# A change to a kernel

A Trainium2 kernel in raw Bass. Each change is traced through the code before it is run; then its result is given, and at the end why.

## The inputs

From the reference program:

~~~python
D_MODEL = 1024
BATCH = 1
SEQ = 512
DEPTH = 2
BLOCK = 128
EPS = 1e-6
HEAD_DIM = 64
SB_HEADS = 8
SW_HEADS = 8
SW_KV_HEADS = 2
SW_GROUP = SW_HEADS // SW_KV_HEADS
WINDOW = 128
SB_WIDTH = SB_HEADS * HEAD_DIM
SW_Q_WIDTH = SW_HEADS * HEAD_DIM
SW_KV_WIDTH = SW_KV_HEADS * HEAD_DIM
EVEN_SPLITS = [SB_WIDTH, SB_WIDTH, SB_WIDTH, SW_Q_WIDTH, SW_KV_WIDTH, SW_KV_WIDTH]
EVEN_IN_WIDTH = sum(EVEN_SPLITS)
EVEN_OUT_WIDTH = SB_WIDTH + SW_Q_WIDTH
REL_BUCKETS = 32
REL_MAX_DIST = 128
MLA_HEADS = 16
MLA_NOPE_DIM = 64
MLA_ROPE_DIM = 32
MLA_V_DIM = 64
MLA_Q_RANK = 384
MLA_KV_RANK = 256
MLA_DOWN_WIDTH = MLA_Q_RANK + MLA_KV_RANK + MLA_ROPE_DIM
ROPE_THETA = 10000.0
FFN_HIDDEN = -(-8 * D_MODEL // (3 * 256)) * 256
N_EVEN = (DEPTH + 1) // 2
N_ODD = DEPTH // 2
F32 = jnp.float32
DEPTH_2 = 1
MIX_DIM = D_MODEL
RWKV_HEADS = 8
RWKV_HEAD_DIM = 64
RWKV_DIM = RWKV_HEADS * RWKV_HEAD_DIM
LORA_W = 64
LORA_A = 64
LORA_G = 128
DIFF_HEADS = 4
DIFF_HEAD_DIM = 64
Q_BLOCK = 128
def setup_inputs(seed=0):
    out = dict(first_inputs(seed))
    for name, value in second_inputs(seed + 1).items():
        if name != "x":
            out[name + "_2"] = value
    return out
def setup_inputs(seed=0):
    import zlib
    import numpy as np
    out = dict(_drawn_inputs(seed))
    spreads = {}
    factors = {'even_sinks': 2.958,
     'mla_q_norm': 8.0,
     'mla_kv_norm': 7.014,
     'k_k_2': 8.0,
     'ln_x_b_2': 5.959,
     'lambda_q1_2': 4.301,
     'lambda_k1_2': 4.157,
     'lambda_q2_2': 5.789,
     'conv_b_2': 3.486}
    for name, (base, spread) in spreads.items():
        noise = np.random.default_rng([zlib.crc32(name.encode()), seed]).standard_normal(out[name].shape)
        drawn = base * np.exp(spread * noise) if base else spread * noise
        out[name] = __import__('jax').numpy.asarray(drawn.astype(out[name].dtype))
    for name, factor in factors.items():
        out[name] = (out[name] * factor).astype(out[name].dtype)
    return out
~~~

## The kernel

This version passes the check below. Parts that the changes do not touch are left out, as marked.

~~~python
from contextlib import ExitStack
import math
import numpy as np
import concourse.bass as bass
from concourse import mybir
F32 = mybir.dt.float32
F32R = mybir.dt.float32r
I32 = mybir.dt.int32
ACT = mybir.ActivationFunctionType
ALU = mybir.AluOpType
AX = mybir.AxisListType
P = 128
SEQ = 512
D = 1024
KT = D // P
# ... lines 16 to 22 left out
DS = math.exp(-0.5)
CH = 128
NCH = SEQ // CH
# ... lines 26 to 96 left out
        for n0 in range(0, total, width):
            units.append((stage, rows(w, 0, kt, n0, min(width, total - n0))))
    def ffn(stage, gate, up, down):
        for n0 in range(0, HID, 256):
# ... lines 101 to 130 left out
    first = {}
# ... lines 132 to 137 left out
def build(nc, d, out, scratch, stages):
    units, first = units_of(stages, d)
# ... lines 140 to 142 left out
        for name, tiles in NORMS.get(s, []):
# ... lines 144 to 152 left out
    with ExitStack() as ctx:
        def sb(name, shape, dt=F32):
            return ctx.enter_context(nc.sbuf_tensor(name, shape, dt))
        def sem(name):
            return ctx.enter_context(nc.semaphore(name))
        bank = [ctx.enter_context(nc.psum_tensor(f"bank{i}", [P, 512], F32)) for i in range(8)]
        nconst = d["const_cols"].shape[1]
        con = sb("con", [P, nconst])
        X = sb("X", [P, KT, SEQ])
        XH = sb("XH", [P, KT, SEQ], F32R)
        XL = sb("XL", [P, KT, SEQ], F32R)
# ... lines 164 to 166 left out
        identR = sb("identR", [P, P], F32R)
        masks = sb("masks", [P, 2, P], F32R)
        vec = sb("vec", [P, 3 * P])
        small = sb("small", [P, 160])
        ARENA = 96 * 256
        arena = sb("arena", [P, ARENA])
        def C(name):
            at, n = CONST_COLS[name]
            return con[:, at:at + n]
        ident = C("ident")
# ... lines 177 to 192 left out
        def V(name, i):
            return vec[:, vcol[name] + i:vcol[name] + i + 1]
        w_loaded = [sem("w_loaded0"), sem("w_loaded1")]
        w_hi_ready = sem("w_hi_ready")
        w_lo_ready = sem("w_lo_ready")
# ... lines 198 to 203 stand in the diff
        setup_ready = sem("setup_ready")
        bias_row = sem("bias_row")
        bias_row_ready = sem("bias_row_ready")
        bias_out = sem("bias_out")
        bias_back = sem("bias_back")
        bias_turned = sem("bias_turned")
        winbias_ready = sem("winbias_ready")
        stored = sem("stored")
        act_link = sem("act_link")
        dve_link = sem("dve_link")
        pool_link = sem("pool_link")
        sq_ready = sem("sq_ready")
        sq_used = sem("sq_used")
# ... lines 217 to 223 stand in the diff
        lin_free = sem("lin_free")
# ... lines 225 to 231 left out
        down_added = sem("down_added")
# ... lines 233 to 239 stand in the diff
        at_t = sem("at_t")
# ... lines 241 to 259 left out
        alibi_loaded = sem("alibi_loaded")
# ... lines 261 to 267 stand in the diff
        krope_spread = sem("krope_spread")
# ... lines 269 to 273 left out
        rw_sum = sem("rw_sum")
        rw_max = sem("rw_max")
        rw_rn = sem("rw_rn")
        rw_d = sem("rw_d")
# ... lines 278 to 284 stand in the diff
        rw_btc = sem("rw_btc")
# ... lines 286 to 299 left out
        rw_y = sem("rw_y")
# ... lines 301 to 310 stand in the diff
        gn_out = sem("gn_out")
        gn_hi = sem("gn_hi")
        gn_lo = sem("gn_lo")
        taken[0] = 0
# ... lines 315 to 320 stand in the diff
        vrow = region(3 * P, 3, P)
# ... lines 322 to 332 left out
        winbias = region(8 * 256, 8, 256)
# ... lines 334 to 360 left out
        sgw = region(4 * SEQ, 4, SEQ)
        kk = region(4 * SEQ, 4, SEQ)
        vv = region(4 * SEQ, 4, SEQ)
# ... lines 364 to 366 left out
        lora = region(2 * SEQ, 2, SEQ)
        wup = NTMP
        taken[0] = base0
        RT = region(5 * 512, 5, 512)
        AM = arena[:, base2:base2 + 4096].rearrange("p (h n) -> p h n", h=8)
        taken[0] = base0
        Xi = region(1024, 2, 512)
        XiT = region(1024, 2, 512)
# ... lines 375 to 396 left out
        epsb = small[:, 154:158]
        subg = small[:, 158:159]
        brow = Sb[:, 0, :]
        winrev = otok_e.rearrange("p a b -> p (a b)").rearrange("p (h n) -> p h n", n=256)
# ... lines 401 to 406 left out
        def VB(i, c, half):
            at = vcol["conv_b_2"] + 22 * half + c
# ... lines 409 to 420 stand in the diff
        ATT["win"] = dict(groups=[[(2, 1, 2, 0), (3, 2, 2, 256)], [(0, 0, 1, 128), (1, 0, 2, 256)]], heads=8, dv=64,
# ... lines 422 to 424 left out
        for half in range(2):
# ... lines 426 to 468 left out
        x_final, before, n_down, n_out = {}, (turned_out, 1), 0, 0
# ... lines 470 to 510 left out
        def chunk(n):
            return slice(n * CH, (n + 1) * CH)
        def base_of(h):
            return 64 * (h % 2)
# ... lines 515 to 528 stand in the diff
                sp.dma_start(dst, src).then_inc(w_loaded[slot], 16)
            def load_plain(u):
                if u >= 2:
                    sp.wait_ge(w_lo_ready, u - 1)
# ... lines 533 to 564 left out
        def _(pool):
            links = [0]
            def link(ins):
                links[0] += 1
                ins.then_inc(pool_link, 1)
# ... lines 570 to 579 stand in the diff
                pool.wait_ge(bias_row_ready, 1)
                pool.dma_start(scratch, brow[0:8, 0:384]).then_inc(bias_out, 16)
                pool.wait_ge(bias_out, 16)
                for h in range(8):
                    src = bass.AP(scratch.tensor, scratch.offset + 384 * h, [[1, P], [1, 256]])
                    pool.dma_start(winrev[:, h, :], src).then_inc(bias_back, 16)
                norm_split("even")
            for s in stages:
# ... lines 588 to 591 left out
                if s == "mla":
                    norm_split("mla")
# ... lines 594 to 600 stand in the diff
                                pool.wait_ge(rope_done, 8 * half + h)
                            pool.wait_ge(lin_free, lin_base[s] + 6 + 16 * half + h + 1)
                            pool.tensor_tensor(qc[64:96, h, :], qc[64:96, h, :], rtmp[64:96, h % 2, :],
                                               ALU.add).then_inc(rope_done, 1)
                if s == "mix2":
                    norm_split("pre")
                    pool.dma_start(lamv[:, 0:256], d["lambdas"].broadcast_to([P, 256])).then_inc(lam_loaded, 16)
# ... lines 608 to 614 stand in the diff
                    for n in range(NCH):
# ... lines 616 to 626 left out
        def _(act):
            links = [0]
            def link(ins):
                links[0] += 1
                ins.then_inc(act_link, 1)
                act.wait_ge(act_link, links[0])
            def exp_and_log():
                act.preload_act_table_set("natural_log_exp_and_others")
            def split(u):
# ... lines 636 to 640 left out
                for to, frm in split_pieces(u, w_raw, w_hi):
                    last = act.activation(to, frm, ACT.Copy)
# ... lines 643 to 648 stand in the diff
                        act.wait_ge(sq_used, t0 + k - 1 if k >= 2 else t0)
                    act.activation(NS[:, k % 2, :], src[:, col + k, :], ACT.Square,
                                   scale=(tiles * P) ** -0.5).then_inc(sq_ready, 1)
                act.wait_ge(sq_used, t0 + tiles)
                link(act.activation(rstd, bank[7][:, :], ACT.Ln, bias=epsb[:, 0:1]))
                act.activation(rstd, rstd, ACT.Exp, scale=-0.5).then_inc(rstd_ready, 1)
            def norm(name):
                use, t0, tiles, src, col, gain, done = norm_plan(name)
                root_mean_squares(name)
                if name in XH_FREE:
                    for k in range(tiles):
# ... lines 660 to 666 stand in the diff
                    dst = XH[:, OT_AT[s] + t, :]
                    if gain is None:
                        act.activation(dst, bank[t % 2][:, :], ACT.Copy).then_inc(ot_hi, 1)
                    else:
                        act.activation(dst, bank[t % 2][:, :], ACT.Copy, scale=gain).then_inc(ot_hi, 1)
            def attention(name):
                A = ATT[name]
                groups, g0, h0 = A["list"], A["g0"], A["h0"]
                def evacuate(n):
                    g = g0 + n
                    h, gi, tiles = groups[n]
# ... lines 678 to 826 left out
            def mix2():
# ... lines 828 to 858 left out
                for t in range(4):
                    act.wait_ge(rw_pre, 2 * t + 1)
                    act.activation(sgw[:, t, :], bank[2 + (2 * t) % 4][:, :], ACT.Sigmoid,
                                   bias=V("w_decay0_2", t)).then_inc(rw_sig, 1)
                    act.wait_ge(rw_pre, 2 * t + 2)
                    act.activation(aa[:, t, :], bank[2 + (2 * t + 1) % 4][:, :], ACT.Sigmoid,
                                   bias=V("w_iclr0_2", t)).then_inc(rw_sig, 1)
                exp_and_log()
                for t in range(4):
                    act.wait_ge(rw_max, t + 1)
                    link(act.activation(RT[:, 1, :], RT[:, 1, :], ACT.Ln, scale=2.0 ** 30))
                    act.activation(RT[:, 1, :], RT[:, 1, :], ACT.Exp, scale=-0.5, bias=epsb[:, 2:3]).then_inc(rw_rn, 1)
                    act.wait_ge(rw_vt, t + 1)
                    act.activation(vtok[:, :, t * P:(t + 1) * P], bank[6][:, :].rearrange("p (a b) -> p a b", b=P),
                                   ACT.Copy).then_inc(rw_vtok, 1)
                    act.wait_ge(rw_d, t + 1)
                    act.activation(RT[:, 1, :], RT[:, 4, :], ACT.Exp, scale=-DS)
                    act.activation(RT[:, 2, :], RT[:, 4, :], ACT.Exp, scale=DS)
                    act.activation(RT[:, 3, :], RT[:, 3, :], ACT.Exp, scale=-DS).then_inc(rw_exp, 1)
                act.wait_ge(rw_facl, 1)
                act.activation(fac[:, :, 0:3], facl[:, :, 0:3], ACT.Exp, scale=-DS).then_inc(rw_fac, 1)
                for n in range(NCH):
                    for part in range(2):
                        act.wait_ge(rw_bt, 2 * n + part + 1)
                        if n >= 1:
                            act.wait_ge(rw_s, n)
                        act.activation(BK[:, part, :], bank[6 + part][:, :], ACT.Copy).then_inc(rw_btc, 1)
# ... lines 886 to 888 left out
                    for level in range(1, LEVELS):
                        for g in range(2):
# ... lines 891 to 894 left out
                            act.activation(Tl[:, g, :], bank[g][:, :], ACT.Copy).then_inc(rw_tc, 1)
                    act.wait_ge(rw_p, n + 1)
                    for e in range(2):
                        last = act.activation(P0.rearrange("p (t e v) -> p t e v", e=2, v=64)[:, :, e, :],
                                              bank[e][:, 0:256].rearrange("p (t v) -> p t v", v=64), ACT.Copy, scale=-1.0)
# ... lines 900 to 909 stand in the diff
                    split(u + 1)
                norm("post")
            exp_and_log()
            split(0)
            act.wait_ge(setup_ready, 1)
# ... lines 915 to 920 left out
        def _(dve):
            links = [0]
            def link(ins):
                links[0] += 1
                ins.then_inc(dve_link, 1)
                dve.wait_ge(dve_link, links[0])
# ... lines 927 to 933 left out
            def norm(name):
                use, t0, tiles, src, col, (gname, gat), done = norm_plan(name)
# ... lines 936 to 953 stand in the diff
                    dst = XL[:, OT_AT[s] + t, :]
                    hi = XH[:, OT_AT[s] + t, :].bitcast(F32)
                    dve.scalar_tensor_tensor(dst, bank[t % 2][:, :], 1.0 if gain is None else gain, hi,
                                             ALU.mult, ALU.subtract).then_inc(ot_lo, 1)
            def attention(name):
                A = ATT[name]
# ... lines 960 to 985 left out
                        dve.tensor_scalar(negm[:, hh % 2, i0:i1 + 1], rowmax[:, hh % 2, i0:i1 + 1], -A["scale"], None,
                                          ALU.mult).then_inc(at_m, 1)
# ... lines 988 to 1041 left out
            def even():
# ... lines 1043 to 1068 left out
                for t in range(4):
# ... lines 1070 to 1075 stand in the diff
                residual("even_out", L)
# ... lines 1077 to 1286 left out
            def rwkv_prepare():
                for t in range(4):
# ... lines 1289 to 1295 left out
                    for n in range(NCH):
                        last = dve.tensor_tensor_scan(RT[:, 4, chunk(n)], C("ones"), sgw[:, t, chunk(n)], 0.0,
                                                      ALU.mult, ALU.add)
                    link(last)
                    cs = RT[:, 4, :].rearrange("p (n c) -> p n c", c=CH)
                    link(dve.tensor_copy(cmid[:, t, :].unsqueeze(2), cs[:, :, 63:64]))
                    link(dve.tensor_tensor(cs, cs, cmid[:, t, :].unsqueeze(2).broadcast_to([P, NCH, CH]), ALU.subtract))
                    dve.tensor_copy(cend[:, t, :].unsqueeze(2), cs[:, :, CH - 1:CH])
                    link(dve.tensor_tensor(RT[:, 3, :], RT[:, 4, :], sgw[:, t, :], ALU.subtract))
                    dve.wait_ge(rw_sum, 2 * t + 1)
                    dve.tensor_scalar(RT[:, 1, :], bank[4][:, :], 1e-24, None, ALU.max).then_inc(rw_max, 1)
                    dve.wait_ge(rw_rn, t + 1)
                    link(dve.tensor_tensor(RT[:, 0, :], RT[:, 0, :], RT[:, 1, :], ALU.mult))
                    dve.wait_ge(rw_vt, t + 1)
                    dve.wait_ge(rw_sum, 2 * t + 2)
                    dve.tensor_tensor(v, v, bank[5][:, :], ALU.mult).then_inc(rw_d, 1)
                    dve.wait_ge(rw_exp, t + 1)
                    kr = KR[:, t, :, :]
                    split3 = lambda x: x.rearrange("p (n c) -> p n c", c=CH)
                    link(dve.tensor_tensor(a, a, RT[:, 0, :], ALU.mult))
                    dve.tensor_tensor(kr[:, :, CH:2 * CH], split3(r), split3(RT[:, 1, :]), ALU.mult)
                    dve.tensor_tensor(kr[:, :, 0:CH], split3(RT[:, 0, :]), split3(RT[:, 3, :]), ALU.mult)
                    dve.tensor_tensor(a, a, RT[:, 2, :], ALU.mult)
                    link(dve.tensor_tensor(k, k, RT[:, 2, :], ALU.mult))
                dve.tensor_tensor(facl[:, :, 0:3], cend[:, :, 0:3], cmid[:, :, 1:4], ALU.add).then_inc(rw_facl, 1)
                link(dve.memset(STt, 0.0))
                dve.wait_ge(rw_fac, 1)
            def rwkv_chunks():
                for n in range(NCH):
                    for h in range(8):
                        dve.wait_ge(rw_a, 8 * n + h + 1)
                        dve.tensor_tensor(AM[:, h, :], bank[h % 4][:, :], C("pair_masks"), ALU.mult).then_inc(rw_am, 1)
# ... lines 1328 to 1346 left out
                    dve.tensor_tensor(y, y, bank[2][:, :].rearrange("p (t c) -> p t c", c=CH), ALU.add).then_inc(rw_yc, 1)
                    dve.wait_ge(rw_s, n + 1)
                    s3 = bank[3][:, 0:256].rearrange("p (t v) -> p t v", v=64)
                    link(dve.tensor_tensor(STt, STt, s3, ALU.add))
                    if n < NCH - 1:
# ... lines 1352 to 1384 stand in the diff
                dve.wait_ge(side_loaded, 32)
# ... lines 1386 to 1395 stand in the diff
                dve.wait_ge(turned, 9 + n + 1)
# ... lines 1397 to 1399 left out
        def _(pe):
            def sum_squares(name):
                use, t0, tiles, src, col, gain, done = norm_plan(name)
# ... lines 1403 to 1408 left out
            def feature_tile(u, kt, n, cols, M, x0, L, first_k=True, last_k=True, norm=None):
# ... lines 1410 to 1416 stand in the diff
                return m
# ... lines 1418 to 1455 left out
            def attention(name):
                A = ATT[name]
# ... lines 1458 to 1547 left out
            def even():
                sum_squares("even")
                L = lin_base["even"]
                for u in tok_units("even_qkv"):
                    j = u - first["even_qkv"]
                    unit(u)
                    for t in range(2 if j < 4 else 4):
# ... lines 1555 to 1561 stand in the diff
                        L += 1
# ... lines 1563 to 1576 left out
                feature_tile(u, KT, 256, whole(0), P, 0, L).then_inc(lin_ready, 1)
                L += 1
                for t in range(4):
                    free(L)
                    token_tile(u, KT, 256, whole(P), P, 0, t, L).then_inc(lin_ready, 1)
# ... lines 1582 to 1587 stand in the diff
                attention("win")
                turn_pairs("even", otok_e, lambda t: (at_on, ATT["win"]["h0"] + 8))
                linear("even_out", L)
            def ffn(s):
# ... lines 1592 to 1598 stand in the diff
                        for c in range(2):
                            b = 2 * part + c
                            if c == 0 and not (isinstance(i, int) and h0 == 0):
                                if s == "ffn2" and not isinstance(i, int):
                                    pe.wait_ge(cv_done, i * 4 + (2 * part - 2))
                                else:
                                    pe.wait_ge(silu_done if s != "ffn2" and part == 0 else hid_done, i * 2 + h0)
# ... lines 1606 to 1612 stand in the diff
                            m.then_inc(g_ready if part == 0 else u_ready, 1)
# ... lines 1614 to 1653 left out
            def mla():
                sum_squares("mla")
                L = lin_base["mla"]
                for u in tok_units("mla_down"):
                    unit(u)
                    j = u - first["mla_down"]
                    for t in range(2):
# ... lines 1661 to 1667 stand in the diff
# ... lines 1668 to 1671 left out
                for half in range(2):
                    for u in tok_units(f"mla_q{half}"):
# ... lines 1674 to 1680 stand in the diff
                    for u in tok_units(f"mla_kv{half}"):
# ... lines 1682 to 1688 stand in the diff
# ... lines 1689 to 1701 left out
            def mix2():
                sum_squares("pre")
                L = lin_base["mix2"]
                for u in tok_units("diff_in"):
                    j = u - first["diff_in"]
                    unit(u)
                    for t in range(2 if j < 4 else 4):
# ... lines 1709 to 1715 stand in the diff
# ... lines 1716 to 1729 left out
            def rwkv_prepare():
# ... lines 1731 to 1740 left out
                for t in range(4):
                    for part in range(2):
                        pe.wait_ge(rw_sqs, 2 * t + part + 1)
                        if t >= 1:
                            pe.wait_ge(rw_d if part else rw_max, t)
                        pe.matmul(bank[4 + part][:, :], C("half_ones"), RT[:, 1 + part, :], start=True, stop=True)\
                          .then_inc(rw_sum, 1)
                    if t >= 1:
                        pe.wait_ge(rw_vtok, t)
                    for n in range(NCH):
# ... lines 1751 to 1754 left out
            def rwkv_chunks():
                for n in range(NCH):
# ... lines 1757 to 1831 left out
                    for h in range(8):
# ... lines 1833 to 1837 left out
# ... lines 1838 to 1852 stand in the diff
                m = pe.transpose(bank[0][:, P * j:P * (j + 1)], vrow[:, j, :], ident)
            m.then_inc(turned, 1)
            pe.wait_ge(x_loaded, 16)
            for f in range(KT):
                if f >= 2:
                    pe.wait_ge(turned_out, f)
# ... lines 1859 to 1877 stand in the diff
            pe.wait_ge(fin, n0 + KT)
# ... lines 1879 to 1890 left out
def kernel(**inputs):
# ... lines 1892 to 1906 left out
    scratch = nc.dram_tensor("bias_rows", (8, 384), F32, kind="Internal").ap()
    build(nc, d, out, scratch, STAGES)
    return run(nc, [feeds], core_ids=[0]).results[0]["out"]
~~~

## The check

Each version is built for the chip and then run in the instruction-level simulator with its race detector on. The run must end, and the outputs must be finite and agree with the reference within bounds. A version can fail by a data race, a semaphore race, a deadlock, NaN or inf, wrong values, a read of memory that it has not written, or a refusal by the build. The simulator fills memory that was never written with NaN and refuses most reads of bytes that still belong to an earlier tile.

## Change 1, to the kernel above

~~~diff
--- before.py
+++ after.py
@@ -198,6 +198,7 @@
         w_used = sem("w_used")
         setup_loaded = sem("setup_loaded")
         x_loaded = sem("x_loaded")
+        consts_loaded = sem("consts_loaded")
         side_loaded = sem("side_loaded")
         turned = sem("turned")
         turned_out = sem("turned_out")
@@ -217,7 +218,7 @@
         rstd_ready = sem("rstd_ready")
         normed = sem("normed")
         norm_hi = sem("norm_hi")
-        norm_lo = sem("norm_lo")
+        norm_lo = [sem("norm_lo_even"), sem("norm_lo_odd")]
         normed_out = sem("normed_out")
         lin_ready = sem("lin_ready")
         lin_act = sem("lin_act")
@@ -233,7 +234,6 @@
         cv_act = sem("cv_act")
         cv_one = sem("cv_one")
         cv_done = sem("cv_done")
-        gelu_done = sem("gelu_done")
         at_s = sem("at_s")
         at_m = sem("at_m")
         at_p = sem("at_p")
@@ -261,7 +261,6 @@
         lam_loaded = sem("lam_loaded")
         lam_prod = sem("lam_prod")
         lam_exp = sem("lam_exp")
-        lam_ready = sem("lam_ready")
         sub_sum = sem("sub_sum")
         sub_rstd = sem("sub_rstd")
         krope_ready = sem("krope_ready")
@@ -278,7 +277,6 @@
         rw_exp = sem("rw_exp")
         rw_vt = sem("rw_vt")
         rw_vtok = sem("rw_vtok")
-        rw_tile = sem("rw_tile")
         rw_facl = sem("rw_facl")
         rw_fac = sem("rw_fac")
         rw_bt = sem("rw_bt")
@@ -301,10 +299,8 @@
         rw_yc = sem("rw_yc")
         rw_s = sem("rw_s")
         rw_st = sem("rw_st")
-        st_zero = sem("st_zero")
         gn_mean = sem("gn_mean")
         gn_cent = sem("gn_cent")
-        gn_sq = sem("gn_sq")
         gn_var = sem("gn_var")
         gn_rstd = sem("gn_rstd")
         gn_gate = sem("gn_gate")
@@ -315,6 +311,9 @@
         NS = region(1024, 2, 512)
         NTMP = region(1024, 2, 512)
         rstd = region(512)
+        normed_ring = arena[:, 0:2048].rearrange("p (a b) -> p a b", b=512)
+        def ring(k):
+            return normed_ring[:, (2 + k) % 4, :]
         base0 = taken[0]
         taken[0] = base0
         xtok = region(4096, ST, D)
@@ -409,12 +408,16 @@
             return vec[:, bass.ds(i * 2 + at, 1)]
         OT_TILES = {"even": 4, "mla": 8, "mix2": 4}
         OT_AT = {"even": 4, "mla": 0, "mix2": 4}
-        split_base, n_split = {}, 0
+        split_base, low_base, n_split, n_low = {}, {}, 0, [0, 0]
         for s in stages:
             for name, tiles in NORMS.get(s, []):
+                low_base[name] = tuple(n_low)
                 if name not in ("fnorm", "post", "fpost"):
                     split_base[name] = n_split
                     n_split += tiles
+                    n_low = [n_low[0] + (tiles + 1) // 2, n_low[1] + tiles // 2]
+        def low_ready(name, k):
+            return norm_lo[k % 2], low_base[name][k % 2] + k // 2 + 1
         def causal_groups():
             return [[(3, 0, 4, 0)], [(2, 0, 3, 0)], [(0, 0, 1, 0), (1, 0, 2, 128)]]
         ATT = {}
@@ -515,14 +518,16 @@
         def half_blocks(x, level, odd):
             b = 1 << level
             return x.rearrange("p (n e b) -> p n e b", e=2, b=b)[:, :, odd, :]
+        GN = ((4, 5, 6), (0, 1, 7))
         SBOFF = {0: 0, 1: 512, 3: 896, 2: 1024}
         SBANK = {0: (0, 0), 1: (1, 0), 3: (1, 384), 2: (2, 0)}
         block = ctx.enter_context(nc.Block())
         @block.sync
         def _(sp):
-            sp.dma_start(con[:, :], d["const_cols"]).then_inc(setup_loaded, 16)
+            sp.dma_start(con[:, 0:P], d["const_cols"][:, 0:P]).then_inc(setup_loaded, 16)
             sp.dma_start(vrow[:, :, :], d["vec_rows"].rearrange("(a p) n -> p a n", p=P)).then_inc(setup_loaded, 16)
             sp.dma_start(xtok[:, :, :], d["x"][0].rearrange("(a p) n -> p a n", p=P)).then_inc(x_loaded, 16)
+            sp.dma_start(con[:, P:nconst], d["const_cols"][:, P:nconst]).then_inc(consts_loaded, 16)
             def load(slot, src):
                 kt, n = src.shape[1], src.shape[2]
                 dst = w_raw[:, slot, 0:kt * n].rearrange("p (t n) -> p t n", n=n)
@@ -570,10 +575,10 @@
                 pool.wait_ge(pool_link, links[0])
             def norm_split(name):
                 use, t0, tiles, src, col, gain, done = norm_plan(name)
-                for k in range(tiles):
+                for k in range(0, tiles, 2):
                     pool.wait_ge(norm_hi, split_base[name] + k + 1)
-                    pool.tensor_tensor(XL[:, col + k, :], NTMP[:, k % 2, :], XH[:, col + k, :].bitcast(F32),
-                                       ALU.subtract).then_inc(norm_lo, 1)
+                    pool.tensor_tensor(XL[:, col + k, :], ring(k), XH[:, col + k, :].bitcast(F32),
+                                       ALU.subtract).then_inc(norm_lo[0], 1)
             if "even" in stages:
                 pool.dma_start(sinks, d["even_sinks"].broadcast_to([P, 8])).then_inc(side_loaded, 16)
                 pool.dma_start(tabx[0:32, :], d["rel_bias_table"]).then_inc(side_loaded, 16)
@@ -594,7 +599,7 @@
                     pool.dma_start(posb.bitcast(I32), d["positions"].broadcast_to([P, SEQ])).then_inc(pos_loaded, 16)
                     norm_split("q")
                     norm_split("kv")
-                    pool.wait_ge(norm_lo, split_base["kv"] + 2)
+                    pool.wait_ge(norm_lo[0], low_base["kv"][0] + 1)
                     for half in range(2):
                         for h in range(8):
                             if half or h:
@@ -608,7 +613,8 @@
                     for h in range(8):
                         pool.dma_start(qd[64:66, h, :], d["alibi"][:, 0, :]).then_inc(alibi_loaded, 16)
                         pool.dma_start(kd[64:66, h, :], d["alibi"][:, 1 + h // 2, :]).then_inc(alibi_loaded, 16)
-                    pool.wait_ge(norm_lo, split_base["pre"] + KT)
+                    for parity in range(2):
+                        pool.wait_ge(*low_ready("pre", KT - 2 + parity))
                     pool.dma_start(wup[0:64, 0, :], d["w_decay_up_2"][0]).then_inc(wup_loaded, 16)
                     pool.dma_start(wup[64:128, 0, :], d["w_iclr_up_2"][0]).then_inc(wup_loaded, 16)
                     pool.dma_start(wup[:, 1, :], d["w_gate_up_2"][0]).then_inc(wup_loaded, 16)
@@ -643,6 +649,9 @@
                 last.then_inc(w_hi_ready, 1)
             def root_mean_squares(name):
                 use, t0, tiles, src, col, gain, done = norm_plan(name)
+                for parity in range(2):
+                    if low_base[name][parity]:
+                        act.wait_ge(norm_lo[parity], low_base[name][parity])
                 for k in range(tiles):
                     act.wait_ge(done[0], done[1] + k + 1)
                     if t0 + k >= 2:
@@ -660,7 +669,7 @@
                         act.wait_ge(normed, split_base[name] + k + 1)
                         if k == 0 and XH_FREE[name] and first[XH_FREE[name]] > 0:
                             act.wait_ge(w_used, first[XH_FREE[name]])
-                        act.activation(XH[:, col + k, :], NTMP[:, k % 2, :], ACT.Copy).then_inc(norm_hi, 1)
+                        act.activation(XH[:, col + k, :], ring(k), ACT.Copy).then_inc(norm_hi, 1)
             def head_pairs_out(s, gain):
                 for t in range(OT_TILES[s]):
                     act.wait_ge(ot_turned, ot_base[s] + t + 1)
@@ -900,10 +909,15 @@
                     last.then_inc(rw_pc, 1)
                     act.wait_ge(rw_u, n + 1)
                     act.activation(P1, bank[4][:, :], ACT.Copy).then_inc(rw_uc, 1)
+                def group_rstd(t):
+                    act.wait_ge(gn_var, t + 1)
+                    link(act.activation(XiT[:, t % 2, :], bank[GN[t % 2][1]][:, :], ACT.Ln, scale=1.0 / 64,
+                                        bias=epsb[:, 3:4]))
+                    act.activation(XiT[:, t % 2, :], XiT[:, t % 2, :], ACT.Exp, scale=-0.5).then_inc(gn_rstd, 1)
+                group_rstd(0)
                 for t in range(4):
-                    act.wait_ge(gn_var, t + 1)
-                    link(act.activation(XiT[:, t % 2, :], bank[5][:, :], ACT.Ln, scale=1.0 / 64, bias=epsb[:, 3:4]))
-                    act.activation(XiT[:, t % 2, :], XiT[:, t % 2, :], ACT.Exp, scale=-0.5).then_inc(gn_rstd, 1)
+                    if t < 3:
+                        group_rstd(t + 1)
                     act.wait_ge(gn_out, t + 1)
                     act.activation(XH[:, t, :], Xi[:, t % 2, :], ACT.Copy).then_inc(gn_hi, 1)
                 for u in tok_units("mix_out"):
@@ -936,18 +950,28 @@
                 dve.wait_ge(rstd_ready, use + 1)
                 for k in range(tiles):
                     if name in XH_FREE:
-                        n = split_base[name] + k
-                        if n >= 2:
-                            dve.wait_ge(norm_lo, n - 1 if k >= 2 else n - k)
-                        dve.scalar_tensor_tensor(NTMP[:, k % 2, :], src[:, col + k, :], V(gname, gat + k), rstd,
+                        if k == 0 and low_base[name][0]:
+                            dve.wait_ge(norm_lo[0], low_base[name][0])
+                        if k >= 4:
+                            dve.wait_ge(*low_ready(name, k - 4))
+                        dve.scalar_tensor_tensor(ring(k), src[:, col + k, :], V(gname, gat + k), rstd,
                                                  ALU.mult, ALU.mult).then_inc(normed, 1)
+                        for j in (k - 1, k):
+                            if j > 0 and j % 2 and (j == k - 1 or j == tiles - 1):
+                                dve.wait_ge(norm_hi, split_base[name] + j + 1)
+                                dve.tensor_tensor(XL[:, col + j, :], ring(j), XH[:, col + j, :].bitcast(F32),
+                                                  ALU.subtract).then_inc(norm_lo[1], 1)
                     elif name == "fnorm":
                         dve.scalar_tensor_tensor(X[:, k, :], X[:, k, :], V(gname, gat + k), rstd,
                                                  ALU.mult, ALU.mult).then_inc(normed_out, 1)
                     else:
-                        link(dve.scalar_tensor_tensor(NTMP[:, k % 2, :], src[:, k, :], V(gname, gat + k), rstd,
-                                                      ALU.mult, ALU.mult))
-                        dve.tensor_tensor(X[:, k, :], X[:, k, :], NTMP[:, k % 2, :], ALU.add).then_inc(normed_out, 1)
+                        links[0] += 1
+                        dve.scalar_tensor_tensor(ring(k), src[:, k, :], V(gname, gat + k), rstd,
+                                                 ALU.mult, ALU.mult).then_inc(dve_link, 1)
+                        for j in ((k - 1,) if k < tiles - 1 else (k - 1, k)):
+                            if j >= 0:
+                                dve.wait_ge(dve_link, links[0] - (k - j))
+                                dve.tensor_tensor(X[:, j, :], X[:, j, :], ring(j), ALU.add).then_inc(normed_out, 1)
             def head_pairs_out(s, gain):
                 for t in range(OT_TILES[s]):
                     dve.wait_ge(ot_hi, ot_base[s] + t + 1)
@@ -1070,6 +1094,10 @@
                     dve.wait_ge(lin_ready, L + 1)
                     dve.tensor_copy(vb[:, t, :], bank[L % 4][:, 0:P]).then_inc(lin_free, 1)
                     L += 1
+                for j in range(4):
+                    dve.wait_ge(bias_turned, j + 2)
+                    dve.tensor_copy(winbias[:, 2 * j:2 * j + 2, :],
+                                    bank[3 + j][:, :].rearrange("p (a b) -> p a b", b=256)).then_inc(winbias_ready, 1)
                 stick_breaking()
                 attention("win")
                 head_pairs_out("even", None)
@@ -1352,33 +1380,45 @@
                         f = fac[:, :, n:n + 1].broadcast_to([P, 4, 64])
                         dve.tensor_tensor(STt, STt, f, ALU.mult).then_inc(rw_st, 1)
             def group_norm():
-                dve.wait_ge(rw_yc, NCH)
-                for t in range(4):
+                def centre(t):
                     y = vv[:, t, :]
                     dve.wait_ge(gn_mean, t + 1)
-                    link(dve.scalar_tensor_tensor(y, bank[4][:, :], -1.0 / 64, y, ALU.mult, ALU.add))
+                    link(dve.scalar_tensor_tensor(y, bank[GN[t % 2][0]][:, :], -1.0 / 64, y, ALU.mult, ALU.add))
                     dve.tensor_tensor(NS[:, t % 2, :], y, y, ALU.mult).then_inc(gn_cent, 1)
+                def finish(t):
+                    y = vv[:, t, :]
                     dve.wait_ge(gn_rstd, t + 1)
                     link(dve.tensor_tensor(y, y, XiT[:, t % 2, :], ALU.mult))
                     link(dve.tensor_scalar(y, y, V("ln_x_w_2", t), V("ln_x_b_2", t), ALU.mult, ALU.add))
                     dve.wait_ge(gn_gate, t + 1)
-                    dve.tensor_tensor(Xi[:, t % 2, :], y, bank[6][:, :], ALU.mult).then_inc(gn_out, 1)
+                    dve.tensor_tensor(Xi[:, t % 2, :], y, bank[GN[t % 2][2]][:, :], ALU.mult).then_inc(gn_out, 1)
+                def low(t):
                     dve.wait_ge(gn_hi, t + 1)
                     dve.tensor_tensor(XL[:, t, :], Xi[:, t % 2, :], XH[:, t, :].bitcast(F32), ALU.subtract)\
                        .then_inc(gn_lo, 1)
+                dve.wait_ge(rw_yc, NCH)
+                centre(0)
+                for t in range(4):
+                    if t < 3:
+                        centre(t + 1)
+                    finish(t)
+                    if t >= 1:
+                        low(t - 1)
+                low(3)
             dve.memset(epsb[:, 0:1], EPS)
             dve.memset(epsb[:, 1:2], SUBLN_EPS)
             dve.memset(epsb[:, 2:3], 15 * math.log(2.0))
             dve.memset(epsb[:, 3:4], RWKV_LN_EPS)
             dve.wait_ge(setup_loaded, 32)
-            dve.tensor_copy(identR[:, :], ident)
-            dve.tensor_copy(masks[:, 0, :], C("mask_qk"))
-            dve.tensor_copy(masks[:, 1, :], C("mask_kq")).then_inc(setup_ready, 1)
+            dve.tensor_copy(identR[:, :], ident).then_inc(setup_ready, 1)
             dve.wait_ge(turned, 1)
             dve.tensor_copy(vec[:, :], bank[0][:, 0:3 * P]).then_inc(turned_out, 1)
             for f in range(KT):
                 dve.wait_ge(turned, f + 2)
                 dve.tensor_copy(X[:, f, :], bank[1 + f % 2][:, :]).then_inc(turned_out, 1)
+            dve.wait_ge(consts_loaded, 16)
+            dve.tensor_copy(masks[:, 0, :], C("mask_qk"))
+            dve.tensor_copy(masks[:, 1, :], C("mask_kq")).then_inc(setup_ready, 1)
             dve.wait_ge(turned_out, 9)
             split(0)
             if "even" in stages:
@@ -1386,10 +1426,6 @@
                 dve.memset(tabx[32:33, :], 1.0).then_inc(bias_row, 1)
                 dve.wait_ge(bias_turned, 1)
                 dve.tensor_copy(brow[0:8, 0:384], bank[3][0:8, 0:384]).then_inc(bias_row_ready, 1)
-                for j in range(4):
-                    dve.wait_ge(bias_turned, j + 2)
-                    dve.tensor_copy(winbias[:, 2 * j:2 * j + 2, :],
-                                    bank[3 + j][:, :].rearrange("p (a b) -> p a b", b=256)).then_inc(winbias_ready, 1)
             for s in stages:
                 {"even": even, "mla": mla, "mix2": mix2, "fnorm": lambda: norm("fnorm")}.get(s, lambda: ffn(s))()
             for n in range(2 * ST):
@@ -1410,7 +1446,7 @@
                 hi, lo = wv(u, n, kt)
                 for k in range(kt):
                     if norm is not None:
-                        pe.wait_ge(norm_lo, norm + k + 1)
+                        pe.wait_ge(*low_ready(norm, k))
                     for j, (w, x) in enumerate(((hi, XH), (hi, XL), (lo, XH))):
                         m = pe.matmul(bank[L % 4][0:M, :], cols(w, k), x[:, x0 + k, :],
                                       start=(first_k and k == 0 and j == 0), stop=(last_k and k == kt - 1 and j == 2))
@@ -1555,7 +1591,7 @@
                         free(L)
                         if j < 4:
                             m = feature_tile(u, KT, 256, whole(P * t), P, 0, L,
-                                             norm=split_base["even"] if j == 0 and t == 0 else None)
+                                             norm="even" if j == 0 and t == 0 else None)
                         else:
                             m = token_tile(u, KT, 256, lambda w, k: w[:, k, :], 256, 0, t, L)
                         m.then_inc(lin_ready, 1)
@@ -1582,6 +1618,10 @@
                     L += 1
                 tick(u)
                 pe.wait_ge(lin_free, L)
+                pe.wait_ge(bias_back, 128)
+                for j in range(4):
+                    pe.matmul(bank[3 + j][:, :], C("flip"), winrev[:, 2 * j:2 * j + 2, :], start=True, stop=True)\
+                      .then_inc(bias_turned, 1)
                 pe.wait_ge(winbias_ready, 4)
                 stick_breaking()
                 pe.wait_ge(sb_olo, 4)
@@ -1592,7 +1632,6 @@
                 name = s if s != "ffn2" else "fpre"
                 sum_squares(name)
                 u0, h0 = first[s + "_up"], hid_base[s]
-                n0 = split_base[name]
                 def body(i):
                     for part in range(2):
                         pe.wait_ge(w_lo_ready, i * 2 + (u0 + part + 1))
@@ -1606,7 +1645,7 @@
                             hi, lo = wv(u0 + part, 256, KT)
                             for k in range(KT):
                                 if isinstance(i, int) and part == 0 and c == 0:
-                                    pe.wait_ge(norm_lo, n0 + k + 1)
+                                    pe.wait_ge(*low_ready(name, k))
                                 for j, (w, x) in enumerate(((hi, XH), (hi, XL), (lo, XH))):
                                     m = pe.matmul(bank[b][:, :], w[:, k, P * c:P * (c + 1)], x[:, k, :],
                                                   start=(k == 0 and j == 0), stop=(k == KT - 1 and j == 2))
@@ -1661,7 +1700,7 @@
                         free(L)
                         if j < 2:
                             m = feature_tile(u, KT, 256, whole(P * t), P, 0, L,
-                                             norm=split_base["mla"] if j == 0 and t == 0 else None)
+                                             norm="mla" if j == 0 and t == 0 else None)
                         else:
                             m = feature_tile(u, KT, 192, whole(64 * t), P, 0, L)
                         m.then_inc(lin_ready, 1)
@@ -1674,7 +1713,7 @@
                         unit(u)
                         for t in range(4):
                             free(L)
-                            norm = split_base["q"] if half == 0 and u == first["mla_q0"] and t == 0 else None
+                            norm = "q" if half == 0 and u == first["mla_q0"] and t == 0 else None
                             feature_tile(u, 3, 512, whole(P * t), P, 0, L, norm=norm).then_inc(lin_ready, 1)
                             L += 1
                         tick(u)
@@ -1682,7 +1721,7 @@
                         unit(u)
                         for t in range(4):
                             free(L)
-                            norm = split_base["kv"] if half == 0 and t == 0 else None
+                            norm = "kv" if half == 0 and t == 0 else None
                             feature_tile(u, 2, D, whole(P * t), P, 3, L, norm=norm).then_inc(lin_ready, 1)
                             L += 1
                         for t in range(4):
@@ -1709,7 +1748,7 @@
                         free(L)
                         if j < 4:
                             m = feature_tile(u, KT, 256, whole(P * t), P, 0, L,
-                                             norm=split_base["pre"] if j == 0 and t == 0 else None)
+                                             norm="pre" if j == 0 and t == 0 else None)
                         else:
                             m = token_tile(u, KT, 256, lambda w, k: w[:, k, :], 256, 0, t, L)
                         m.then_inc(lin_ready, 1)
@@ -1838,15 +1877,21 @@
                         m = pe.matmul(o, BK[:, 1, c], vtok[:, n, hv], start=False, stop=True)
                     m.then_inc(rw_s, 1)
             def group_norm():
+                def mean_and_gate(t):
+                    if t >= 2:
+                        pe.wait_ge(gn_out, t - 1)
+                    pe.matmul(bank[GN[t % 2][0]][:, :], C("half_ones"), vv[:, t, :], start=True, stop=True)\
+                      .then_inc(gn_mean, 1)
+                    pe.matmul(bank[GN[t % 2][2]][:, :], wup[:, 1, P * t:P * (t + 1)], lora[:, 1, :],
+                              start=True, stop=True).then_inc(gn_gate, 1)
                 pe.wait_ge(rw_yc, NCH)
+                mean_and_gate(0)
                 for t in range(4):
-                    if t >= 1:
-                        pe.wait_ge(gn_out, t)
-                    pe.matmul(bank[4][:, :], C("half_ones"), vv[:, t, :], start=True, stop=True).then_inc(gn_mean, 1)
-                    pe.matmul(bank[6][:, :], wup[:, 1, P * t:P * (t + 1)], lora[:, 1, :], start=True, stop=True)\
-                      .then_inc(gn_gate, 1)
+                    if t < 3:
+                        mean_and_gate(t + 1)
                     pe.wait_ge(gn_cent, t + 1)
-                    pe.matmul(bank[5][:, :], C("half_ones"), NS[:, t % 2, :], start=True, stop=True).then_inc(gn_var, 1)
+                    pe.matmul(bank[GN[t % 2][1]][:, :], C("half_ones"), NS[:, t % 2, :], start=True, stop=True)\
+                      .then_inc(gn_var, 1)
                 pe.wait_ge(gn_lo, 4)
             pe.wait_ge(setup_loaded, 32)
             for j in range(3):
@@ -1859,19 +1904,13 @@
                 for i in range(ST):
                     m = pe.transpose(bank[1 + f % 2][:, P * i:P * (i + 1)], xtok[:, i, P * f:P * (f + 1)], ident)
                 m.then_inc(turned, 1)
-            pe.wait_ge(setup_ready, 1)
+            pe.wait_ge(setup_ready, 2)
             pe.wait_ge(turned_out, 9)
             if "even" in stages:
                 pe.wait_ge(side_loaded, 32)
                 pe.wait_ge(bias_row, 1)
                 pe.matmul(bank[3][0:8, 0:384], tabx, C("buckets")[0:33, :], start=True, stop=True).then_inc(bias_turned, 1)
-                pe.wait_ge(bias_back, 128)
-                for j in range(4):
-                    if j == 0:
-                        pe.wait_ge(bias_row_ready, 1)
-                    pe.matmul(bank[3 + j][:, :], C("flip"), winrev[:, 2 * j:2 * j + 2, :], start=True, stop=True)\
-                      .then_inc(bias_turned, 1)
-                pe.wait_ge(winbias_ready, 4)
+                pe.wait_ge(bias_row_ready, 1)
             for s in stages:
                 {"even": even, "mla": mla, "mix2": mix2, "fnorm": lambda: sum_squares("fnorm")}.get(s, lambda: ffn(s))()
             fin, n0 = x_final["end"]
~~~

### Trace

1. Hunks in order.
- Semaphores: `consts_loaded` added; `norm_lo` becomes a list of two; `gelu_done`, `lam_ready`, `rw_tile`, `st_zero` and `gn_sq` removed.
- Arena: `normed_ring` over `arena[:, 0:2048]` as four slots of 512, with `ring(k)` = slot (2+k)%4.
- Counts: `low_base`, `n_low`, `low_ready`.
- Loads: `con` in two DMAs; `GN` bank triples.
- Pool: `norm_split` takes even tiles only, and its waits change.
- ACT: `root_mean_squares` waits on `norm_lo`; the hi copy reads `ring(k)`; group norm is pipelined.
- DVE: `norm` uses the ring and makes odd low parts, and the post norms lag one tile; `winbias` evacuation moves to `even`; group norm is pipelined; the masks move later.
- PE: `norm=` takes names; the flip matmuls move to `even`; group norm pipelined; the setup waits change.

2. Setup. Are constants read before they arrive? `setup_loaded` 32 now covers columns 0 to P-1 and `vrow`. The early readers are the transposes and `identR`, both through `ident`. The offset of `ident` in `CONST_COLS` is left out. The masks wait `consts_loaded` 16, and PE waits `setup_ready` 2, whose second increment follows that wait on DVE, before it uses `C("buckets")`. ACT waits `setup_ready` 1, with the epsb memsets ahead of it on DVE; its later lines are partly left out. Nothing printed fails.

3. Parity counts. For "even" with KT=8, Pool makes tiles 0,2,4,6 on `norm_lo[0]`, and DVE makes 1,3,5,7 on `norm_lo[1]`. `low_ready(name, 5)` is `norm_lo[1]`, base+3, which is the third odd tile. For q (3 tiles) the counts are (2,1), matching `(tiles+1)//2` and `tiles//2`. For kv (2 tiles) they are (1,1), and DVE at k=1 reaches j=1 through `j == tiles - 1`. Each semaphore has one incrementing engine, so no wait has two possible suppliers.

4. Does the split norm stall? At k=2 DVE waits `norm_hi` base+2, for which ACT needs `normed` base+2, issued at k=1. At k=4 it waits Pool's tile 0, which needs `norm_hi` base+1. At k=5 it waits its own odd tile 1, issued at k=2. At k=7 j=6 is even and j=7 is the last tile, so it is done there. The loop ends.

5. Ring against NS in split norms. With `taken[0] = 0` just before, `NS = region(1024, 2, 512)` lies at 0 to 1023 and `NTMP` at 1024 to 2047. Thus `ring(0)`, `ring(1)` are NTMP's slots and `ring(2)`, `ring(3)` are `NS[:,0]`, `NS[:,1]`. DVE first writes `ring(2)` after `rstd_ready`, which ACT raises after `sq_used` reaches t0+tiles, so PE has read all squares of that norm. Squares of the following norm are fenced by `act.wait_ge(norm_lo[parity], low_base[name][parity])`, which counts all earlier low parts. Closed for norms that have low parts.

6. Ring against NS in the post norms. The `else` branch, for "post" and "fpost", also writes `ring(k)`, hence NS at k=2,3,6,7. The `n_low` counts exclude "post" and "fpost", so the new ACT fence says nothing about them. What then orders the next norm's squares after these ring accesses? The only other printed waits are `act.wait_ge(done[0], done[1] + k + 1)` and the `sq_used` waits. The full `norm_plan` and bookkeeping are left out; the starting value `(turned_out, 1)` and the `+ k + 1` form show a per-tile count, and the post branch raises `normed_out` once per X tile.

7. First trips of DVE `norm("post")` by hand, 8 tiles.
- k=0: `ring(0)`, slot 2, no add, since j=-1.
- k=1: `ring(1)`, slot 3; then add for X tile 0, `normed_out` +1.
- k=2: `ring(2)`, slot 0 = `NS[:,0]`; then add for tile 1.
- k=3: `ring(3)`, slot 1 = `NS[:,1]`; add for tile 2 reads slot 0.
- k=6: slot 0 again; k=7: slot 1 again, and tiles 6 and 7 are added, reading slots 0 and 1.

The next norm reads X, so its tile 0 becomes ready at the first `normed_out`. ACT then issues `act.activation(NS[:, k % 2, :], ..., ACT.Square` into slot 0. DVE's k=2 write to slot 0 comes after that increment, and ACT waits for nothing later. The two writes are unordered, and so are DVE's k=6 write and the adds that read slot 0.

8. Could another wait close step 7? The `low_base` fence for "fpre" counts low parts through "pre", long since met. `sq_used` for k=0 concerns earlier squares, which PE finished before post's `rstd_ready`. ACT itself issued that `rstd_ready`, so its queue moves on while DVE works through the post loop. The same shape appears again from "fpost" to "fnorm". In the old code squares went to NS and the product to NTMP, so the overlap is new. The ffn lines on ACT before "fpre" are left out, but an unrelated split there would not order slot 0 against DVE's k=6 write.

9. Post-norm DVE links. At k=1 `links[0] - 1` waits the stt of k=0; at k=7 the waits are L-1, then L. Read after write on DVE is covered by semaphores, which the Trainium skill says the DRAIN alone does not give. Closed.

10. Group norm. PE's `mean_and_gate(2)` waits `gn_out` 1; `finish(0)` needs `gn_rstd` 1 from `gn_var` 1, issued in PE's t=0 trip. `NS[:,0]`, `XiT[:,0]` and banks 4,5,6 are reused for t=2 behind that same chain. `finish(2)` overwrites `Xi[:,0]` after `low(0)`, which waited `gn_hi` 1. Trip t=3 skips the lookahead and `low(3)` ends it. No cycle.

11. Window bias. PE waits `lin_free` L and `bias_back` 128 before writing banks 3 to 6, and DVE copies at `bias_turned` 2 to 5 in order before `stick_breaking`. PE waits `winbias_ready` 4. `winrev` stays live longer over `otok_e`'s bytes, whose other overlaps are left out. Nothing printed conflicts.

12. Weighing. The split-norm ring closes through parity counts, and group norm closes through `gn_out`. The post-norm ring overlays NS with no fence against the next norm's squares, on any schedule. The forecast is a data race on `NS[:,0]` and `NS[:,1]` between ACT's squares and DVE's ring accesses, with wrong values only a possible consequence. The remaining doubt is the hidden plan of `done`.

Verdict before the run: it fails with a data race (chance of passing: 13 in 100).

### Result

The version failed with a data race.

~~~text
RaceCondition: Single-core race (core 0)
WRITE(arena) without proper synchronization with prior op WRITE(arena) which is DVE instruction #1121, but this WRITE is only synchronized with DVE instructions through #1120.
Prior Instruction I-4869 : DVE TensorScalarPtr out=[dt.float32@arena_set:[[24576, 128], [1, 512]]] in=[dt.float32@arena_set+17920:[[24576, 128], [1, 512]], dt.float32@vec_set+50:[[384, 128], [1, 1]], dt.float32@arena_set+2048:[[24576, 128], [1, 512]]] op0=AluOpType.mult reverse0=False op1=AluOpType.mult reverse1=False apply_transpose=False is_tensor_scalar_addr=False is_scalar_tensor_tensor=True is_tensor_tensor_scan=False negate_second_output=False  update:S[dve_link]++1
Current Instruction I-2464 : ACT Activation wait:S[sq_used]>=61 out=[dt.float32@arena_set:[[24576, 128], [1, 512]]] in=[dt.float32@X_set:[[4096, 128], [1, 512]], 0, 0.03125, 0] func=ActivationFunctionType.Square  update:S[sq_ready]++1
~~~

## Trying a fix

Steps 6 to 8 found this: ACT's Square behind `sq_used` 61, likely tile 0 of "fpre", writes `NS[:,0]`, ordered only through DVE #1120, likely the first `normed_out`; #1121 is `ring(2)`. ACT must first await every post add, which also keeps the ring and lag.

~~~diff
--- before.py
+++ after.py
@@ -653,4 +653,6 @@
                     if low_base[name][parity]:
                         act.wait_ge(norm_lo[parity], low_base[name][parity])
+                if name in ("fpre", "fnorm"):
+                    act.wait_ge(done[0], done[1] + tiles)
                 for k in range(tiles):
                     act.wait_ge(done[0], done[1] + k + 1)
~~~

The last add follows every ring write and read of the post norm on DVE, so the full `done` count orders the squares behind them all. The wait is the one that tile 7 already made, so it asks for no new increment, and the post loop needs no later square. The risks are the hidden meaning of `done` and a second race in "ffn2" or "fpost" that the first stop hid. Chance of passing: 83 in 100.

The patched version passed the check.

The run confirms the fence; the patched version was not run on a chip. It cures the fault and keeps the ring and the lagged adds. It gives up the overlap of the next norm's squares with the post adds. Naming "fpre" and trusting `done` rested on left-out lines. "ACT must first await every post add" is too strong: products kept apart from NS need no such wait.

## Why change 1 failed

The deciding rule, that two engines' writes to one place need a wait that orders them, comes from the message. Before the change the post products went to `NTMP`, at 1024 to 2047, apart from NS, so the squares could start tile by tile.

A chip would be exposed too: the Trainium skill's architecture page calls unsynchronised concurrent access to the same memory a real hazard. Here a square or a product can be lost (not run).

The trace in hindsight. The forecast was right. Step 7 decided it, with the k=2 trip against the square that the first `normed_out` lets go.

Steps 6 and 12 left the `done` plan in doubt; the message settles it for the norm it caught, whose square was ordered only through the instruction just before the k=2 product. Steps 2, 8 and 11 rested partly on left-out lines: the offset of `ident`, ACT's ffn lines and the other overlaps of `otok_e`. Step 8's pair from "fpost" to "fnorm" also assumed a stage order that is not printed, and it is likely false: if two ffn norms of eight tiles come before "mix2", the squares ahead of "fpre" number 53 without "fnorm" and 61 with it, so the message's `sq_used` 61 puts "fnorm" before "fpre". The patched version keeps the split setup load, the moved window bias and the pipelined group norm as the change wrote them, and its pass bears out the steps that closed them in the simulator. No second fault showed.

To carry over. When a scratch buffer is widened over a neighbouring one, check every branch that uses it, including those that the new fence's counts leave out. For each, find which wait orders its last access before the neighbour's next writer, above all where progress is signalled tile by tile.
